# A change to a kernel

A Trainium2 kernel in raw Bass. Each change is traced through the code before it is run; then its result is given, and at the end why.

## The inputs

From the reference program:

~~~python
D_MODEL = 1024
BATCH = 1
SEQ = 256
DEPTH = 2
N_HEADS = 8
HEAD_DIM = D_MODEL // N_HEADS
ROT_DIM = HEAD_DIM // 4
ROPE_THETA = 500000.0
D_FF = ((8 * D_MODEL // 3 + 255) // 256) * 256
MOBA_BLOCK = 256
MOBA_TOPK = 3
MOBA_Q_CHUNK = 64
SB_Q_BLOCK = 128
N_A_LAYERS = DEPTH // 2
N_B_LAYERS = DEPTH - N_A_LAYERS
DEEPNORM_ALPHA = (2.0 * DEPTH) ** 0.25
DEEPNORM_BETA = (8.0 * DEPTH) ** -0.25
LN_EPS = 1e-5
N_SUB = 3
NEG_INF = -1e30
kernel_name = 'yoco_moba_stickbreak_macaron_deepnorm_adaln'
_drawn_inputs = setup_inputs
def setup_inputs(seed: int = 0) -> dict:
    key = jax.random.key(seed)
    ks = jax.random.split(key, 14)
    d, f = D_MODEL, D_FF
    nrm = jax.random.normal
    return {
        'x': nrm(ks[0], (BATCH, SEQ, d), jnp.float32),
        'c': nrm(ks[1], (BATCH, d), jnp.float32),
        'w_ada': nrm(ks[2], (DEPTH, d, 3 * N_SUB * d), jnp.float32) * (0.1 * d ** -0.5),
        'b_ada': nrm(ks[3], (DEPTH, 3 * N_SUB * d), jnp.float32) * 0.01,
        'ln_g': 1.0 + 0.02 * nrm(ks[4], (DEPTH, N_SUB, d), jnp.float32),
        'ln_b': 0.02 * nrm(ks[5], (DEPTH, N_SUB, d), jnp.float32),
        'w_ffn_in': nrm(ks[6], (DEPTH, 2, d, 2 * f), jnp.float32) * d ** -0.5,
        'w_ffn_out': nrm(ks[7], (DEPTH, 2, f, d), jnp.float32) * (f ** -0.5 * DEEPNORM_BETA),
        'w_qkv_a': nrm(ks[8], (N_A_LAYERS, d, 3 * d), jnp.float32) * d ** -0.5,
        'w_q_b': nrm(ks[9], (N_B_LAYERS, d, d), jnp.float32) * d ** -0.5,
        'w_kv_ada': nrm(ks[10], (d, 2 * d), jnp.float32) * (0.1 * d ** -0.5),
        'b_kv_ada': nrm(ks[11], (2 * d,), jnp.float32) * 0.01,
        'w_kv_b': nrm(ks[12], (d, 2 * d), jnp.float32) * d ** -0.5,
        'w_o': nrm(ks[13], (DEPTH, d, d), jnp.float32) * (d ** -0.5 * DEEPNORM_BETA),
    }
def setup_inputs(seed=0):
    import zlib
    import numpy as np
    out = dict(_drawn_inputs(seed))
    spreads = {}
    factors = {'b_ada': 8.0, 'b_kv_ada': 8.0}
    for name, (base, spread) in spreads.items():
        noise = np.random.default_rng([zlib.crc32(name.encode()), seed]).standard_normal(out[name].shape)
        drawn = base * np.exp(spread * noise) if base else spread * noise
        out[name] = __import__('jax').numpy.asarray(drawn.astype(out[name].dtype))
    for name, factor in factors.items():
        out[name] = (out[name] * factor).astype(out[name].dtype)
    return out
~~~

## The kernel

This version passes the check below. Parts that the changes do not touch are left out, as marked.

~~~python
from contextlib import ExitStack
import numpy as np
import concourse.bass as bass
from concourse import mybir
F32 = mybir.dt.float32
F32R = mybir.dt.float32r
BF16 = mybir.dt.bfloat16
ACT = mybir.ActivationFunctionType
ALU = mybir.AluOpType
AX = mybir.AxisListType
P = 128
D = 1024
SEQ = 256
KT = D // P
TT = SEQ // P
HEADS = 8
DH = D // HEADS
ROT = DH // 4
DFF = 2816
STEPS = DFF // 256
LOOPS = (STEPS - 3) // 2
DEPTH = 2
ALPHA = (2.0 * DEPTH) ** 0.25
EPS = 1e-5
SCALE = DH ** -0.5
CH = 2048
RAW = 6
STAGED = 8
SPL = 3
MODS = 9
FFN_CHUNKS = 3 * STEPS
N_FFN = [0] * 4
N_FFN[0] = 0
N_QKV = N_FFN[0] + FFN_CHUNKS
N_WO = [N_QKV + 12, 0]
N_FFN[1] = N_WO[0] + 4
N_KV = N_FFN[1] + FFN_CHUNKS
N_FFN[2] = N_KV + 8
N_Q = N_FFN[2] + FFN_CHUNKS
N_WO[1] = N_Q + 4
N_FFN[3] = N_WO[1] + 4
N_ALL = N_FFN[3] + FFN_CHUNKS
KV = 2
ORDER = [(0, 0), (0, 1), (0, 3), (0, 4), (0, 6), (0, 7), (0, 2), (0, 5),
         (KV, 0), (KV, 1), (1, 0), (1, 1), (0, 8),
         (1, 3), (1, 4), (1, 6), (1, 7), (1, 2), (1, 5), (1, 8)]
UNITS = len(ORDER)
BIAS_AT = [{0: 0, KV: MODS, 1: MODS + 2}[layer] + j for layer, j in ORDER]
def unit(layer, j):
    return ORDER.index((layer, j))
H_OF = [(unit(0, 0), unit(0, 1), None),
        (unit(0, 3), unit(0, 4), 0),
        (unit(0, 6), unit(0, 7), 1),
        (unit(KV, 0), unit(KV, 1), 2),
        (unit(1, 0), unit(1, 1), None),
        (unit(1, 3), unit(1, 4), 3),
        (unit(1, 6), unit(1, 7), 4)]
GATE_OF = [unit(0, 2), unit(0, 5), unit(0, 8), unit(1, 2), unit(1, 5), unit(1, 8)]
def kept(u):
    return sum(v not in GATE_OF for v in range(u + 1))
FIRST_UNIT = [unit(0, 3), unit(KV, 0), unit(1, 3), None]
START_PRODUCTS = (24, 24)
WAIT_PRODUCTS = (13, 6)
GATE_W = [0.5, 1.0, 0.5, 0.5, 1.0, 0.5]
C_ID, C_TRI, C_CAUSAL, C_STRICT, C_KEEP, C_COS, C_SIN, C_ROT = (
    0, 128, 256, 384, 512, 640, 896, 1152)
C_ALL = 1280
NORM_OF_FFN = [0, 2, 3, 5]
LAST_CHUNK = [N_FFN[0] + FFN_CHUNKS - 1, N_WO[0] + 3, N_FFN[1] + FFN_CHUNKS - 1,
              N_FFN[2] + FFN_CHUNKS - 1, N_WO[1] + 3, N_FFN[3] + FFN_CHUNKS - 1]
H_OF_FFN = [0, 2, 4, 6]
def build(nc, x, c, w_ada, b_ada, ln_g, ln_b, w_ffn_in, w_ffn_out, w_qkv_a, w_q_b,
          w_kv_ada, b_kv_ada, w_kv_b, w_o, consts, out):
    ctx = ExitStack()
    with ctx:
        def sb(name, shape, dt=F32):
            return ctx.enter_context(nc.sbuf_tensor(name, shape, dt))
        def sem(name):
            return ctx.enter_context(nc.semaphore(name))
        raw = sb("raw", [P, RAW, CH])
        w_hi = sb("w_hi", [P, SPL, CH], F32R)
        w_lo = sb("w_lo", [P, SPL, CH], F32R)
        ada = sb("ada", [P, 2, 2, 1024])
        acc = sb("acc", [P, 1024])
        bias0 = sb("bias0", [P, 1024])
        x_sb = sb("x_sb", [P, TT, D])
        hT_hi = sb("hT_hi", [P, KT, SEQ], F32R)
# ... lines 88 to 97 left out
        v_sb = sb("v_sb", [P, TT, D])
        cst = sb("cst", [P, C_ALL])
        modT = sb("modT", [P, UNITS, KT])
        coef = sb("coef", [P, len(H_OF), 2, KT])
        rowsT = sb("rowsT", [P, 256])
# ... lines 103 to 118 left out
        acc0 = tmp[:, 512:1536]
        ident = cst[:, C_ID:C_ID + P]
        tri = cst[:, C_TRI:C_TRI + P]
        causal = cst[:, C_CAUSAL:C_CAUSAL + P]
        strict = cst[:, C_STRICT:C_STRICT + P]
        keep = cst[:, C_KEEP:C_KEEP + P]
        ident_b, causal_b, strict_b = (masks[:, i, :] for i in range(3))
        cos_t = cst[0:ROT, C_COS:C_COS + SEQ]
        sin_t = cst[0:ROT, C_SIN:C_SIN + SEQ]
        rot_m = cst[0:ROT, C_ROT:C_ROT + P]
        silu_t = tmp[:, 0:512].rearrange("p (j t) -> p j t", j=2)
        a_full = tmp[:, 512:1024].rearrange("p (j t) -> p j t", j=2)
# ... lines 131 to 136 left out
        psum = ctx.enter_context(nc.psum_tensor("psum", [P, 8, 512], F32))
# ... lines 138 to 143 left out
        start_bank = [y[2:4], y[0:2]]
        raw_in = [sem(f"raw_in{i}") for i in range(RAW)]
        w_hi_ready = sem("w_hi_ready")
        w_lo_ready = sem("w_lo_ready")
        w_used = sem("w_used")
        ada_in = [sem(f"ada_in{i}") for i in range(2)]
        staged_in = [sem(f"staged_in{i}") for i in range(3)]
        bias_in = sem("bias_in")
        acc_steps = sem("acc_steps")
        unit_out = sem("unit_out")
        mod_ready = sem("mod_ready")
        second_half_kept = sem("second_half_kept")
        masks_ready = sem("masks_ready")
        cst_in = sem("cst_in")
        x_in = sem("x_in")
        c_in = sem("c_in")
        rows_in = sem("rows_in")
        set_up = sem("set_up")
        cond_ready = sem("cond_ready")
        rows_turned = sem("rows_turned")
# ... lines 164 to 181 left out
        sd_ready = sem("sd_ready")
        xn_ready = sem("xn_ready")
        centre_done = sem("centre_done")
        x_scaled_done = sem("x_scaled_done")
        x_ready = sem("x_ready")
        out_done = sem("out_done")
        proj_kept = sem("proj_kept")
        rot_ready = sem("rot_ready")
        rope_done = sem("rope_done")
        score_ready = sem("score_ready")
        nmax_ready = sem("nmax_ready")
        exp_done = sem("exp_done")
        prob_ready = sem("prob_ready")
        probT_ready = sem("probT_ready")
        probT_kept = sem("probT_kept")
        pv_ready = sem("pv_ready")
        yT_hi_ready = sem("yT_hi_ready")
        yT_lo_ready = sem("yT_lo_ready")
        z_ready = sem("z_ready")
        abs_done = sem("abs_done")
        expn_done = sem("expn_done")
        ln1p_done = sem("ln1p_done")
        keepsum_ready = sem("keepsum_ready")
        stick_ready = sem("stick_ready")
        weight_ready = sem("weight_ready")
        def bank_of(i):
            return start_bank if i == 0 else tr_bank
        block = ctx.enter_context(nc.Block())
        def rows_by_tile(w):
            return w.rearrange("(k p) n -> p k n", p=P)
        def ada_view(w):
            return w.rearrange("(p k) n -> p k n", k=8)
        def columns_chunk(w, start):
            return [rows_by_tile(w)[:, half * 4:half * 4 + 4, bass.ds(start, 256)] for half in range(2)]
        def inner_chunk(w, start):
            return [rows_by_tile(w)[:, :, bass.ds(start + half * DFF, P)] for half in range(2)]
        def rows_chunk(w, start):
            return [rows_by_tile(w[bass.ds(start + half * P, P), :]) for half in range(2)]
        def staged(m):
            if m < RAW:
                return raw[:, m, :].rearrange("p (k n) -> p k n", k=2), raw_in[m]
            return ada[:, m % 2, :, :], staged_in[m % 2]
        PROJ = ([(N_QKV + i, w_qkv_a[0], 256 * i) for i in range(12)],
                [(N_KV + i, w_kv_b, 256 * i) for i in range(8)],
                [(N_Q + i, w_q_b[0], 256 * i) for i in range(4)])
        @block.sync
        def _(sp):
            def load(n, halves, at=None):
                if at is not None or n >= RAW:
                    sp.wait_ge(w_lo_ready, n - RAW + 1 if at is None else at + (n - RAW + 1))
                else:
                    sp.wait_ge(acc_steps, 2 * n + 2)
                for half, src in enumerate(halves):
                    dst = raw[:, n % RAW, half * (CH // 2):(half + 1) * (CH // 2)]
                    sp.dma_start(dst.rearrange("p (k n) -> p k n", n=src.shape[2]), src).then_inc(raw_in[n % RAW], 16)
            def load_step(w_in, w_out, n, s, b=None):
                at, c = (None, 0) if b is None else (6 * b, 512 * b)
                load(n + 3 * s - 1, inner_chunk(w_in, c + 256 * s), at)
                load(n + 3 * s, inner_chunk(w_in, c + (256 * s + P)), at)
                load(n + 3 * s + 1, rows_chunk(w_out, c + 256 * (s - 1)), at)
            def load_ffn(f):
                w_in, w_out, n = w_ffn_in[f // 2, f % 2], w_ffn_out[f // 2, f % 2], N_FFN[f]
                load(n, inner_chunk(w_in, 0))
                load(n + 1, inner_chunk(w_in, P))
                peeled = 2 if f == 0 else 0
                for s in range(1, 1 + peeled):
                    load_step(w_in, w_out, n, s)
                if f == 0:
                    sp.dma_start(cst[:, P:], consts[:, P:]).then_inc(cst_in, 16)
                with sp.Fori(0, (STEPS - 1 - peeled) // 2) as b:
                    for s in (1 + peeled, 2 + peeled):
                        load_step(w_in, w_out, n, s, b)
                load(n + FFN_CHUNKS - 1, rows_chunk(w_out, DFF - 256))
            def load_wo(layer):
                for j in range(4):
                    load(N_WO[layer] + j, rows_chunk(w_o[layer], 256 * j))
            sp.dma_start(cond[:, :], c.rearrange("a (p k) -> p (a k)", k=8)).then_inc(c_in, 16)
            for m in range(STAGED):
                dst, landed = staged(m)
                src = ada_view(w_ada[0])[:, 2 * (m % 4):2 * (m % 4) + 2, D * (m // 4):D * (m // 4 + 1)]
                if m < STAGED - 1:
                    sp.dma_start(dst, src).then_inc(landed, 16)
                else:
                    sp.dma_start(dst[:, 0, :], src[:, 0, :]).then_inc(landed, 16)
                    sp.dma_start(dst[:, 1, :], src[:, 1, :]).then_inc(staged_in[2], 16)
                if m == 3:
                    sp.dma_start(cst[:, 0:P], consts[:, 0:P]).then_inc(cst_in, 16)
            for t in range(TT):
                sp.dma_start(x_sb[:, t, :], x[0, t * P:(t + 1) * P, :]).then_inc(x_in, 16)
            load_ffn(0)
            for n, w, at in PROJ[0]:
                load(n, columns_chunk(w, at))
            load_wo(0)
            load_ffn(1)
            for n, w, at in PROJ[1]:
                load(n, columns_chunk(w, at))
            load_ffn(2)
            for n, w, at in PROJ[2]:
                load(n, columns_chunk(w, at))
            load_wo(1)
            load_ffn(3)
            for t in range(TT):
                for half in range(2):
                    sp.wait_ge(x_ready, 2 * 5 + 2 * t + half + 1)
                    cols = slice(half * (D // 2), (half + 1) * (D // 2))
                    sp.dma_start(out[0, t * P:(t + 1) * P, cols], x_sb[:, t, cols]).then_inc(out_done, 16)
            sp.wait_ge(out_done, 64)
        @block.gpsimd
        def _(pool):
            def load_unit(u):
                layer, j = ORDER[u]
                w, b = (w_kv_ada, b_kv_ada) if layer == KV else (w_ada[layer], b_ada[layer])
                if u in GATE_OF:
                    g = GATE_OF.index(u)
                    if g:
                        pool.wait_ge(acc_steps, 8 * GATE_OF[g - 1] + 1)
                    else:
                        pool.wait_ge(set_up, 1)
                    pool.dma_start(bias0[0:1, :], b[j * D:(j + 1) * D].rearrange("(a n) -> a n", a=1))\
                        .then_inc(bias_in, 16)
                for q in range(4):
                    pool.wait_ge(acc_steps, 8 * u + 2 * q - 2)
                    pool.dma_start(ada[:, q % 2, :, :],
                                   ada_view(w)[:, 2 * q:2 * q + 2, j * D:(j + 1) * D])\
                        .then_inc(ada_in[q % 2], 16)
            for u in range(STAGED // 4, UNITS):
                load_unit(u)
        @block.scalar
        def _(act):
            def split_hi(n, at=0, turn=0):
                act.wait_ge(raw_in[n % RAW], 32 * (n // RAW + 1) + 16 + 32 * turn)
                if n >= SPL:
                    act.wait_ge(w_used, n + at - SPL + 1)
                nc.scalar.activation(w_hi[:, n % SPL, :], raw[:, n % RAW, :], ACT.Copy).then_inc(w_hi_ready, 1)
            def silu(f, n, s, t, at=0):
                act.wait_ge(w_used, (n + 3 * s - 1 if s else n) + t + 1 + at)
                nc.scalar.activation(silu_t[:, t, :], gu[t][:, 0:SEQ], ACT.Silu).then_inc(silu_ready, 1)
            def inner_hi(f, s, t, turn=0):
                act.wait_ge(a_ready, 2 * STEPS * f + 2 * s + t + 1 + 4 * turn)
                nc.scalar.activation(a_hi[:, s % 2, t, :], a_full[:, t, :], ACT.Copy).then_inc(a_hi_ready, 1)
            def ffn_step(f, n, s, at=0, turn=0):
                for t in range(2):
                    silu(f, n, s, t, at)
                    split_hi(n + 3 * s + 2 + t, at, turn)
                    inner_hi(f, s, t, turn)
                split_hi(n + 3 * s + 4, at, turn)
            def ffn(f):
                first_unit = FIRST_UNIT[f]
                n = N_FFN[f]
                ffn_step(f, n, 0)
                with act.Fori(0, LOOPS) as b:
                    for s in (1, 2):
                        ffn_step(f, n, s, at=6 * b, turn=b)
                    if first_unit is not None:
                        keep_unit(b + first_unit)
                load_ln_rows(NORM_OF_FFN[f])
                ffn_step(f, n, STEPS - 2)
                s = STEPS - 1
                silu(f, n, s, 0)
                split_hi(n + 3 * s + 2)
                inner_hi(f, s, 0)
                silu(f, n, s, 1)
                if f < 3:
                    split_hi(n + 3 * s + 3)
                inner_hi(f, s, 1)
                nc.scalar.preload_act_table(ACT.Sqrt)
                keep_gate(NORM_OF_FFN[f])
            def keep_unit(u, tiles=KT):
                act.wait_ge(unit_out, u + 1)
                for k in range(tiles):
                    src = misc[k // 4][:, (k % 4) * P:(k % 4 + 1) * P]
                    last = nc.scalar.activation(src, src, ACT.Copy,
                                                accum_out=modT[:, bass.ds(u, 1), k:k + 1].rearrange("p a k -> p (a k)"))
                last.then_inc(mod_ready, 1)
            def load_ln_rows(i):
                if i:
                    act.wait_ge(x_ready, 2 * i)
                act.dma_start(g_row[:, :], ln_g[i // 3, i % 3, :].partition_broadcast(P)).then_inc(ln_row_in, 16)
                act.dma_start(b_row[:, :], ln_b[i // 3, i % 3, :].partition_broadcast(P)).then_inc(ln_row_in, 16)
            def keep_gate(i):
                act.wait_ge(unit_out, GATE_OF[i] + 1)
                nc.scalar.activation(gate[:, :], misc2, ACT.Copy, scale=-GATE_W[i], bias=GATE_W[i])\
                  .then_inc(gate_ready, 1)
            def h_modulate(i, t, hi_too=False):
                act.wait_ge(turned, 4 * i + 2 * t + 1)
                act.wait_ge(coef_ready, i + 1)
                for k in range(KT // 2):
                    last = nc.scalar.activation(h_fulls[t][:, k, :], bank_of(i)[t][0][:, k * P:(k + 1) * P], ACT.Identity,
                                                scale=coef[:, i, 0, k:k + 1], bias=coef[:, i, 1, k:k + 1])
                    if t == 1 and k % 2 == 1:
                        last.then_inc(h_act, 1)
                        if hi_too:
# ... lines 374 to 379 left out
            def h_hi(i, t):
                if t == 1:
                    for pair in range(4):
                        h_hi_pair(i, pair)
                    return
                act.wait_ge(h_act, 3 * i + 1)
                nc.scalar.activation(hT_hi[:, 0:4, 0:P], h_fulls[0][:, 0:4, :], ACT.Copy).then_inc(h_hi_ready, 1)
                act.wait_ge(h_dve, 3 * i + 1)
                nc.scalar.activation(hT_hi[:, 4:8, 0:P], h_fulls[0][:, 4:8, :], ACT.Copy).then_inc(h_hi_ready, 1)
            def h_hi_pair(i, pair):
                act.wait_ge(h_act if pair < 2 else h_dve, 3 * i + 2 + pair % 2)
                k = 2 * pair
                nc.scalar.activation(hT_hi[:, k:k + 2, P:SEQ], h_fulls[1][:, k:k + 2, :], ACT.Copy)\
                  .then_inc(h_hi_ready, 1)
            def deviation(i, t):
                act.wait_ge(mean_ready, 2 * i + t + 1)
                nc.scalar.activation(y_tok[t], z[:, t, :], ACT.Square, bias=nmean[:, t:t + 1],
                                     accum_out=sq[:, t:t + 1]).then_inc(sq_ready, 1)
                act.wait_ge(sq_ready, 2 * i + t + 1)
                nc.scalar.activation(sd[:, t:t + 1], sq[:, t:t + 1], ACT.Sqrt, scale=1.0 / D, bias=eps_t[:, 0:1])\
                  .then_inc(sd_ready, 1)
            def norm(i, h, last_chunk):
                deviation(i, 0)
                h_modulate(h, 0)
                deviation(i, 1)
                h_hi(h, 0)
                h_modulate(h, 1, hi_too=True)
                split_hi(last_chunk + 2)
            def keep_yT(layer, h):
                act.wait_ge(pv_ready, HEADS * layer + h + 1)
                nc.scalar.activation(hT_hi[:, h, :], gu[h % 2][:, 0:SEQ], ACT.Copy).then_inc(yT_hi_ready, 1)
            nc.scalar.preload_act_table(ACT.Silu)
            for r, w in enumerate((ln_g, ln_b)):
                act.dma_start(tmp[0:48, r * P:(r + 1) * P], w.rearrange("l s (k p) -> (l s k) p", p=P))\
                   .then_inc(rows_in, 16)
            for block_, row, b, first, rows in ((0, 0, b_ada[0], 0, 72), (0, 72, b_kv_ada, 0, 8),
                                                (1, 0, b_kv_ada, 8, 8), (1, 8, b_ada[1], 0, 72)):
                act.dma_start(tmp[row:row + rows, (2 + block_) * P:(3 + block_) * P],
                              b.rearrange("(k p) -> k p", p=P)[first:first + rows, :]).then_inc(rows_in, 16)
# ... lines 419 to 430 left out
            norm(0, 1, LAST_CHUNK[0])
            n = N_QKV
            for i in range(8):
                split_hi(n + i + 2)
# ... lines 435 to 442 left out
            def keep_v(i):
                act.wait_ge(w_used, n + 8 + i + 1)
                nc.scalar.activation(v_sb[:, :, 256 * i:256 * i + 256],
                                     gu[i % 2].rearrange("p (t n) -> p t n", t=2), ACT.Copy).then_inc(proj_kept, 1)
            def soft_exp(h):
                act.wait_ge(nmax_ready, h + 1)
                if h >= 2:
                    act.wait_ge(probT_ready, h - 1)
                nc.scalar.activation(prob[:, h % 2, 0:P], y[h % 2][:, 0:P], ACT.Exp, scale=SCALE,
                                     bias=nmx[:, h, 0:1], accum_out=rs[:, h, 0:1])
                nc.scalar.activation(prob[:, h % 2, P:384], y[h % 2][:, P:384], ACT.Exp, scale=SCALE,
                                     bias=nmx[:, h, 1:2], accum_out=rs[:, h, 1:2]).then_inc(exp_done, 1)
            def keep_probT(h):
                act.wait_ge(probT_ready, h + 1)
                nc.scalar.activation(qT[:, h, :], y[2 + h % 2][:, 0:SEQ], ACT.Copy)
                nc.scalar.activation(kT[:, h, 0:P], y[2 + h % 2][:, SEQ:384], ACT.Copy).then_inc(probT_kept, 1)
# ... lines 459 to 467 left out
            keep_gate(1)
            split_hi(N_WO[0] + 2)
            keep_yT(0, 4)
            keep_yT(0, 5)
            split_hi(N_WO[0] + 3)
            keep_yT(0, 6)
            keep_yT(0, 7)
            split_hi(N_WO[0] + 4)
            nc.scalar.preload_act_table(ACT.Sqrt)
            norm(1, 2, LAST_CHUNK[1])
# ... lines 478 to 481 left out
            for i in range(8):
# ... lines 483 to 492 left out
                if i < 4:
                    nc.scalar.activation(kT[:, 2 * i:2 * i + 2, :], gu[i % 2].rearrange("p (h t) -> p h t", h=2),
                                         ACT.Copy).then_inc(proj_kept, 1)
                else:
                    nc.scalar.activation(v_sb[:, :, 256 * (i - 4):256 * (i - 4) + 256],
                                         gu[i % 2].rearrange("p (t n) -> p t n", t=2), ACT.Copy)\
# ... lines 499 to 502 left out
            nc.scalar.preload_act_table_set("natural_log_exp_and_others")
            n = N_Q
            def stick_logs(h):
                act.wait_ge(z_ready, h + 1)
                if h >= 4:
                    act.wait_ge(pv_ready, HEADS + h - 3)
                nc.scalar.activation(stick[:, h % 4, :], y[h % 4][:, 0:384], ACT.Abs).then_inc(abs_done, 1)
                act.wait_ge(abs_done, h + 1)
                nc.scalar.activation(stick[:, h % 4, :], stick[:, h % 4, :], ACT.Exp, scale=-1.0).then_inc(expn_done, 1)
                act.wait_ge(expn_done, h + 1)
                nc.scalar.activation(stick[:, h % 4, :], stick[:, h % 4, :], ACT.Ln, bias=1.0).then_inc(ln1p_done, 1)
            def stick_weights(h):
                act.wait_ge(stick_ready, h + 1)
                nc.scalar.activation(stick[:, h % 4, :], y[h % 4][:, 0:384], ACT.Exp).then_inc(weight_ready, 1)
# ... lines 517 to 528 left out
            for h in range(2, HEADS + 3):
# ... lines 530 to 535 left out
                if h == HEADS:
                    split_hi(N_WO[1] + 1)
                if h == HEADS + 2:
                    split_hi(N_WO[1] + 2)
# ... lines 540 to 549 left out
        def _(dve):
            steps = [0]
            def own(instruction):
                steps[0] += 1
                instruction.then_inc(dve_step, 1)
                dve.wait_ge(dve_step, steps[0])
            def split_lo(n, at=0):
                dve.wait_ge(w_hi_ready, n + at + 1)
                nc.vector.tensor_tensor(w_lo[:, n % SPL, :], raw[:, n % RAW, :], w_hi[:, n % SPL, :].bitcast(F32),
                                        ALU.subtract).then_inc(w_lo_ready, 1)
            def accumulate(u, q, gate_i=None):
                sums = acc[:, :]
                if isinstance(u, int) and u < STAGED // 4:
# ... lines 563 to 566 left out
                else:
                    src = ada[:, q % 2, :, :]
                    dve.wait_ge(ada_in[q % 2], 32 * u + (16 * (q // 2) + 16 - 8 * STAGED))
                    if q == 0:
                        dve.wait_ge(unit_out, u)
                for r in range(2):
# ... lines 573 to 575 left out
                    if q == 0 and r == 0:
                        if gate_i is None:
                            nc.vector.tensor_scalar(sums, src[:, r, :], factor, None, ALU.mult).then_inc(acc_steps, 1)
                            continue
                        dve.wait_ge(bias_in, 16 * gate_i + 16)
                        base = bias0[:, :]
                    else:
                        dve.wait_ge(acc_steps, 8 * u + 2 * q + r)
                        base = sums
                    nc.vector.scalar_tensor_tensor(out=sums, in0=src[:, r, :], scalar=factor, in1=base,
                                                   op0=ALU.mult, op1=ALU.add).then_inc(acc_steps, 1)
            def coefficients(i):
                shift, scale, norm_i = H_OF[i]
# ... lines 589 to 603 left out
            def inner(f, s, t, turn=0):
                dve.wait_ge(silu_ready, 2 * STEPS * f + 2 * s + t + 1 + 4 * turn)
                nc.vector.tensor_tensor(a_full[:, t, :], gu[t][:, SEQ:2 * SEQ], silu_t[:, t, :], ALU.mult)\
                  .then_inc(a_ready, 1)
            def inner_lo(f, s, t, turn=0):
                dve.wait_ge(a_hi_ready, 2 * STEPS * f + 2 * s + t + 1 + 4 * turn)
                nc.vector.tensor_tensor(a_lo[:, s % 2, t, :], a_full[:, t, :], a_hi[:, s % 2, t, :].bitcast(F32),
                                        ALU.subtract).then_inc(a_lo_ready, 1)
            def ffn_step(f, n, s, at=0, turn=0, u=None, parts=((), (), ()), gate_i=None):
                for t in range(2):
                    inner(f, s, t, turn)
                    for q in parts[t]:
                        accumulate(u, q, gate_i)
                    split_lo(n + 3 * s + 2 + t, at)
                    inner_lo(f, s, t, turn)
                for q in parts[2]:
                    accumulate(u, q, gate_i)
                split_lo(n + 3 * s + 4, at)
# ... lines 622 to 659 left out
            def h_lo_half(i, half):
                dve.wait_ge(h_hi_ready, 6 * i + half + 1)
                nc.vector.tensor_tensor(hT_lo[:, 4 * half:4 * half + 4, 0:P],
                                        h_fulls[0][:, 4 * half:4 * half + 4, :],
                                        hT_hi[:, 4 * half:4 * half + 4, 0:P].bitcast(F32),
                                        ALU.subtract).then_inc(h_lo_ready, 1)
            def h_lo_pair(i, pair):
                dve.wait_ge(h_hi_ready, 6 * i + 2 + pair + 1)
                k = 2 * pair
                nc.vector.tensor_tensor(hT_lo[:, k:k + 2, P:SEQ], h_fulls[1][:, k:k + 2, :],
                                        hT_hi[:, k:k + 2, P:SEQ].bitcast(F32), ALU.subtract).then_inc(h_lo_ready, 1)
            def residual(t, c0, width, part):
                cols = slice(c0, c0 + width)
                own(nc.vector.tensor_tensor(z[:, t, cols], y_tok[t][:, cols], gate[:, cols], ALU.mult))
                own(nc.vector.scalar_tensor_tensor(out=z[:, t, cols], in0=x_sb[:, t, cols], scalar=ALPHA,
                                                   in1=z[:, t, cols], op0=ALU.mult, op1=ALU.add,
                                                   accum_out=total[:, part:part + 1]))
            def residual_first(i):
                dve.wait_ge(gate_ready, i + 1)
                dve.wait_ge(y_ready, 2 * i + 1)
                residual(0, 0, D, 0)
                nc.vector.tensor_scalar(nmean[:, 0:1], total[:, 0:1], -1.0 / D, None, ALU.mult).then_inc(mean_ready, 1)
                dve.wait_ge(y_ready, 2 * i + 2)
                residual(1, 0, D // 2, 1)
            def residual_second(i):
                dve.wait_ge(w_used, LAST_CHUNK[i] + 1)
                residual(1, D // 2, D // 2, 2)
                nc.vector.tensor_scalar(nmean[:, 1:2], total[:, 1:2], total[:, 2:3], -1.0 / D, ALU.add, ALU.mult)\
                  .then_inc(mean_ready, 1)
            def normalise(i, t):
                dve.wait_ge(sd_ready, 2 * i + t + 1)
                own(nc.vector.reciprocal(rstd[:, t:t + 1], sd[:, t:t + 1]))
                for half in range(2):
                    part = z[:, t, half * (D // 2):(half + 1) * (D // 2)]
                    nc.vector.tensor_scalar(part, part, nmean[:, t:t + 1], rstd[:, t:t + 1],
                                            ALU.add, ALU.mult).then_inc(xn_ready, 1)
            def x_scaled(i, t):
                dve.wait_ge(ln_row_in, 32 * (i + 1))
                dve.wait_ge(xn_ready, 4 * i + 2 * t + 2)
                nc.vector.tensor_tensor(x_sb[:, t, :], z[:, t, :], g_row[:, :], ALU.mult).then_inc(x_scaled_done, 1)
            def x_shifted(i, t):
                dve.wait_ge(x_scaled_done, 2 * i + t + 1)
                nc.vector.tensor_tensor(x_sb[:, t, :], x_sb[:, t, :], b_row[:, :], ALU.add).then_inc(x_ready, 1)
# ... lines 703 to 715 left out
            def last_norm(i):
                def centred(t):
                    nc.vector.scalar_tensor_tensor(out=x_sb[:, t, :], in0=z[:, t, :], scalar=nmean[:, t:t + 1],
                                                   in1=g_row[:, :], op0=ALU.add, op1=ALU.mult).then_inc(centre_done, 1)
                def scaled(t):
                    dve.wait_ge(sd_ready, 2 * i + t + 1)
                    own(nc.vector.reciprocal(rstd[:, t:t + 1], sd[:, t:t + 1]))
                    dve.wait_ge(centre_done, t + 1)
                    for half in range(2):
                        cols = slice(half * (D // 2), (half + 1) * (D // 2))
                        nc.vector.scalar_tensor_tensor(out=x_sb[:, t, cols], in0=x_sb[:, t, cols],
                                                       scalar=rstd[:, t:t + 1], in1=b_row[:, cols],
                                                       op0=ALU.mult, op1=ALU.add).then_inc(x_ready, 1)
# ... lines 729 to 736 left out
                scaled(1)
            def keep_yT(layer, h):
                dve.wait_ge(yT_hi_ready, HEADS * layer + h + 1)
                nc.vector.tensor_tensor(hT_lo[:, h, :], gu[h % 2][:, 0:SEQ], hT_hi[:, h, :].bitcast(F32),
                                        ALU.subtract).then_inc(yT_lo_ready, 1)
            def keep_second_half(u):
                dve.wait_ge(unit_out, u + 1)
                nc.vector.reduce_sum(modT[:, u, KT // 2:KT], misc[1].rearrange("p (k n) -> p k n", n=P), AX.X)\
                  .then_inc(second_half_kept, 1)
            nc.vector.memset(eps_t[:, :], EPS)
            nc.vector.memset(neg_ones[:, :], -1.0)
            nc.vector.memset(zeros[:, :], 0.0)
            nc.vector.memset(bias0[:, :], 0.0).then_inc(set_up, 1)
            dve.wait_ge(cond_ready, 1)
            for u in range(2):
# ... lines 752 to 771 left out
            def rope(i):
                side = (qT, kT)[i // 4][0:ROT, 2 * (i % 4):2 * (i % 4) + 2, :]
                two = [ROT, 2, SEQ]
                dve.wait_ge(rot_ready, i + 1)
                if i:
                    dve.wait_ge(rope_done, i)
                own(nc.vector.tensor_tensor(rope_t.rearrange("p (h t) -> p h t", h=2),
                                            misc[i % 2][0:ROT, :].rearrange("p (h t) -> p h t", h=2),
                                            sin_t.unsqueeze(1).to_broadcast(two), ALU.mult))
                own(nc.vector.tensor_tensor(side, side, cos_t.unsqueeze(1).to_broadcast(two), ALU.mult))
                nc.vector.tensor_tensor(side, side, rope_t.rearrange("p (h t) -> p h t", h=2), ALU.add)\
                  .then_inc(rope_done, 1)
            for i in range(8):
# ... lines 785 to 787 left out
                if i == 0:
                    dve.wait_ge(cst_in, 32)
                    for m, mask in enumerate((ident, causal, strict)):
                        last = nc.vector.tensor_copy(masks[:, m, :], mask)
# ... lines 792 to 794 left out
            def soft_max(h):
                dve.wait_ge(score_ready, h + 1)
                nc.vector.reduce_max(mx[:, h, 0:1], y[h % 2][:, 0:P], AX.X)
                own(nc.vector.reduce_max(mx[:, h, 1:2], y[h % 2][:, P:384], AX.X))
                nc.vector.tensor_scalar(nmx[:, h, :], mx[:, h, :], -SCALE, None, ALU.mult).then_inc(nmax_ready, 1)
            def soft_scale(h):
                dve.wait_ge(exp_done, h + 1)
                own(nc.vector.reciprocal(rinv[:, h, :], rs[:, h, :]))
                nc.vector.tensor_scalar(prob[:, h % 2, 0:P], prob[:, h % 2, 0:P], rinv[:, h, 0:1], None, ALU.mult)
                nc.vector.tensor_scalar(prob[:, h % 2, P:384], prob[:, h % 2, P:384], rinv[:, h, 1:2], None,
                                        ALU.mult).then_inc(prob_ready, 1)
# ... lines 806 to 844 left out
            def stick_sums(h):
                dve.wait_ge(ln1p_done, h + 1)
                if h >= 2:
                    dve.wait_ge(stick_ready, h - 1)
                own(nc.vector.scalar_tensor_tensor(out=sp_t[:, h % 2, :], in0=y[h % 4][:, 0:384], scalar=0.0,
                                                   in1=stick[:, h % 4, :], op0=ALU.max, op1=ALU.add))
                nc.vector.tensor_tensor(sp_t[:, h % 2, 0:P], sp_t[:, h % 2, 0:P], keep, ALU.mult)
                nc.vector.tensor_tensor(sp_t[:, h % 2, SEQ:384], sp_t[:, h % 2, SEQ:384], keep, ALU.mult)\
                  .then_inc(keepsum_ready, 1)
# ... lines 854 to 872 left out
        def _(pe):
            def three(dst, stat, mov, start, stop):
                (s_hi, s_lo), (m_hi, m_lo) = stat, mov
                nc.tensor.matmul(dst, s_hi, m_hi, start=start, stop=False)
                nc.tensor.matmul(dst, s_hi, m_lo, start=False, stop=False)
                return nc.tensor.matmul(dst, s_lo, m_hi, start=False, stop=stop)
            def w_cols(n, k, j, inner):
                at, width = (j * 1024 + k * P if inner else k * 256 + j * P), P
                return w_hi[:, n % SPL, at:at + width], w_lo[:, n % SPL, at:at + width]
            def w_wide(n, k):
                at = k * 256
                return w_hi[:, n % SPL, at:at + 256], w_lo[:, n % SPL, at:at + 256]
            def w_rows(n, j, half):
                at = j * 1024 + half * 512
                return w_hi[:, n % SPL, at:at + 512], w_lo[:, n % SPL, at:at + 512]
            def h_all(k):
                return hT_hi[:, k, :], hT_lo[:, k, :]
            def h_tok(k, t):
                return hT_hi[:, k, t * P:(t + 1) * P], hT_lo[:, k, t * P:(t + 1) * P]
            def turn_tile(src, t, ready=None, banks=tr_bank):
                for k in range(KT):
                    if ready and k % 4 == 0:
                        pe.wait_ge(ready[0], ready[1] + k // 4)
                    last = nc.tensor.transpose(banks[t][k // 4][:, (k % 4) * P:(k % 4 + 1) * P],
                                               src[:, t, k * P:(k + 1) * P], ident)
                    if k % 4 == 3:
                        last.then_inc(turned, 1)
            def turn_unit(u, sums=acc):
                pe.wait_ge(acc_steps, 8 * u + 8)
                for k in range(KT):
                    last = nc.tensor.transpose(misc[k // 4][:, (k % 4) * P:(k % 4 + 1) * P],
                                               sums[:, k * P:(k + 1) * P], ident)
                last.then_inc(unit_out, 1)
            def spread_gate(i):
                pe.wait_ge(acc_steps, 8 * GATE_OF[i] + 8)
                for half in range(2):
                    last = nc.tensor.matmul(misc[half], neg_ones[:, :], acc[:, half * 512:(half + 1) * 512],
                                            start=True, stop=True)
                last.then_inc(unit_out, 1)
            def columns_out(n, dst, inner=False, at=0, h=None):
                pe.wait_ge(w_lo_ready, n + at + 1)
                for j in range(2):
                    for k in range(KT):
                        if h is not None and j == 0 and k % 2 == 0:
                            pe.wait_ge(h_lo_ready, 6 * h + (2, 3, 5, 6)[k // 2])
                        last = three(dst[:, j * SEQ:(j + 1) * SEQ], w_cols(n, k, j, inner), h_all(k),
                                     k == 0, k == KT - 1)
                last.then_inc(w_used, 1)
            def tokens_out(n, dst, signal_first=False):
                pe.wait_ge(w_lo_ready, n + 1)
                for t in range(TT):
                    for k in range(KT):
                        last = three(dst[:, t * 256:(t + 1) * 256], h_tok(k, t), w_wide(n, k),
                                     k == 0, k == KT - 1)
                    if t == 0 and signal_first:
                        last.then_inc(kv_tile_done, 1)
                last.then_inc(w_used, 1)
            def clear(bank):
                nc.tensor.matmul(bank, zeros[:, 0:P], zeros[:, :], start=True, stop=False)
            def stay_busy(times):
                for _ in range(times):
                    nc.tensor.matmul(gu[0], zeros[:, 0:P], zeros[:, :], start=True, stop=True)
            def first_pair(n, h, src, ready, inner=False):
                if src is not None:
                    for t in range(TT):
                        turn_tile(src, t, ready(t))
                        if inner and t == 1:
                            clear(y[2])
                            clear(y[3])
                        stay_busy(WAIT_PRODUCTS[t] - (2 if inner and t == 1 else 0))
                for c in range(2):
                    if c == 1 and n == N_FFN[2]:
                        pe.wait_ge(proj_kept, 20)
                    columns_out(n + c, gu[c], inner, h=None if c else h)
            def add_rows(n, operand, t, first=False, last=False, halves=(0, 1)):
                for j in range(2):
                    hi, lo = operand(j, t)
                    for half in halves:
                        m = w_rows(n, j, half)
                        dst = y[2 * t + half]
                        nc.tensor.matmul(dst, hi, m[0], start=first and j == 0, stop=False)
                        nc.tensor.matmul(dst, hi, m[1], start=False, stop=False)
                        end = nc.tensor.matmul(dst, lo, m[0], start=False, stop=last and j == 1)
                return end
            def last_pair(n, operands, waits):
                for c in range(2):
                    pe.wait_ge(w_lo_ready, n + c + 1)
                    pe.wait_ge(*waits[c])
                    end = add_rows(n + c, operands[c], 0, last=c == 1)
# ... lines 962 to 969 left out
            def in_tile(f, n, s, t, at=0, turn=0):
                pe.wait_ge(a_ready, 2 * STEPS * f + 2 * s + t - 1 + 4 * turn)
                columns_out(n + 3 * s - 1 + t, gu[t], inner=True, at=at)
            def inner(s):
                return lambda j, t: (a_hi[:, s % 2, j, t * P:(t + 1) * P], a_lo[:, s % 2, j, t * P:(t + 1) * P])
            def inner_done(f, s, turn=0):
                return a_lo_ready, 2 * STEPS * f + 2 * s + 2 + 4 * turn
            def ffn_out(f, n, s, at=0, turn=0):
                pe.wait_ge(*inner_done(f, s, turn))
                pe.wait_ge(w_lo_ready, n + 3 * s + 4 + at + 1)
                add_rows(n + 3 * s + 4, inner(s), 0)
                add_rows(n + 3 * s + 4, inner(s), 1).then_inc(w_used, 1)
            def ffn(f, src, ready):
# ... lines 983 to 996 left out
                for t in range(2):
                    in_tile(f, n, STEPS - 1, t)
                pe.wait_ge(mod_ready, kept(GATE_OF[NORM_OF_FFN[f]]))
                spread_gate(NORM_OF_FFN[f])
                last_pair(n + FFN_CHUNKS - 2, (inner(STEPS - 2), inner(STEPS - 1)),
                          (inner_done(f, STEPS - 2), inner_done(f, STEPS - 1)))
            def normed(i):
                return lambda t: (xn_ready, 4 * i + 2 * t + 1)
            def weigh_values(layer, h, first, second):
                if layer == 0:
                    pe.wait_ge(probT_kept, h + 1)
                if h >= 2:
                    pe.wait_ge(yT_lo_ready, HEADS * layer + h - 1)
                nc.tensor.matmul(gu[h % 2][:, 0:SEQ], v_sb[:, 0, h * DH:(h + 1) * DH], first, start=True, stop=False)
                nc.tensor.matmul(gu[h % 2][:, P:SEQ], v_sb[:, 1, h * DH:(h + 1) * DH], second, start=False, stop=True)\
                  .then_inc(pv_ready, 1)
            def heads_pair(j):
                return lambda jj, t: h_tok(2 * j + jj, t)
            def output_rows(layer, j):
                pe.wait_ge(yT_lo_ready, HEADS * layer + 2 * j + 2)
                pe.wait_ge(w_lo_ready, N_WO[layer] + j + 1)
                add_rows(N_WO[layer] + j, heads_pair(j), 0, first=j == 0)
                add_rows(N_WO[layer] + j, heads_pair(j), 1, first=j == 0).then_inc(w_used, 1)
            def output_end(layer):
                last_pair(N_WO[layer] + 2, (heads_pair(2), heads_pair(3)),
                          ((yT_lo_ready, HEADS * layer + 6), (yT_lo_ready, HEADS * layer + 8)))
            pe.wait_ge(set_up, 1)
            pe.wait_ge(cst_in, 16)
            pe.wait_ge(rows_in, 96)
            for r in range(2):
# ... lines 1027 to 1043 left out
            def rotate(i):
                pe.wait_ge(proj_kept, i + 1)
                if i >= 2:
                    pe.wait_ge(rope_done, i - 1)
                nc.tensor.matmul(misc[i % 2], rot_m,
                                 (qT, kT)[i // 4][0:ROT, 2 * (i % 4):2 * (i % 4) + 2, :].rearrange("p h t -> p (h t)"),
                                 start=True, stop=True).then_inc(rot_ready, 1)
            first_pair(N_QKV, 1, z, normed(0))
            pe.wait_ge(cst_in, 32)
            rotate(0)
            for i in range(2, 8):
# ... lines 1055 to 1057 left out
            def scores(h):
                pe.wait_ge(rope_done, 4 + h // 2 + 1)
                if h >= 2:
                    pe.wait_ge(exp_done, h - 1)
                s = y[h % 2]
                nc.tensor.matmul(s[:, 0:P], qT[:, h, 0:P], kT[:, h, 0:P], start=True, stop=False)
                nc.tensor.matmul(s[:, 0:P], ident_b, causal_b, start=False, stop=True)
                nc.tensor.matmul(s[:, P:384], qT[:, h, P:SEQ], kT[:, h, :], start=True, stop=False)
                nc.tensor.matmul(s[:, SEQ:384], ident_b, causal_b, start=False, stop=True).then_inc(score_ready, 1)
            def turn_probs(h):
                pe.wait_ge(prob_ready, h + 1)
                if h >= 2:
                    pe.wait_ge(probT_kept, h - 1)
                for b in range(3):
                    last = nc.tensor.transpose(y[2 + h % 2][:, b * P:(b + 1) * P], prob[:, h % 2, b * P:(b + 1) * P],
                                               ident)
                last.then_inc(probT_ready, 1)
            def values_out(i):
                pe.wait_ge(proj_kept, 8 + i - 1)
                tokens_out(N_QKV + 8 + i, gu[i % 2])
# ... lines 1078 to 1110 left out
            def stick_scores(h):
                s = y[h % 4]
                nc.tensor.matmul(s[:, 0:SEQ], kT[:, h, 0:P], qT[:, h, :], start=True, stop=True)
                nc.tensor.matmul(s[:, SEQ:384], kT[:, h, P:SEQ], qT[:, h, P:SEQ], start=False, stop=True,
                                 skip_group_check=True).then_inc(z_ready, 1)
            def stick_log_weights(h):
                pe.wait_ge(keepsum_ready, h + 1)
                s, first, second = y[h % 4], sp_t[:, h % 2, 0:SEQ], sp_t[:, h % 2, SEQ:384]
                for dst, stat, mov in ((s[:, 0:SEQ], tri, first), (s[:, P:SEQ], neg_ones[:, :], second),
                                       (s[:, SEQ:384], tri, second), (s[:, 0:P], ident_b, strict_b),
                                       (s[:, SEQ:384], ident_b, strict_b)):
                    last = nc.tensor.matmul(dst, stat, mov, start=False, stop=True, skip_group_check=True)
                last.then_inc(stick_ready, 1)
# ... lines 1124 to 1144 left out
_INS = ["x", "c", "w_ada", "b_ada", "ln_g", "ln_b", "w_ffn_in", "w_ffn_out", "w_qkv_a", "w_q_b",
# ... lines 1146 to 1164 left out
def kernel(**inputs):
# ... lines 1166 to 1169 left out
    for name in _INS:
        a = np.ascontiguousarray(inputs[name])
        arrays["in_" + name] = a
        args.append(nc.dram_tensor("in_" + name, a.shape, mybir.dt.from_np(a.dtype), kind="ExternalInput").ap())
    arrays["in_consts"] = shape_constants()
    args.append(nc.dram_tensor("in_consts", (P, C_ALL), F32, kind="ExternalInput").ap())
    args.append(nc.dram_tensor("out", (1, SEQ, D), F32, kind="ExternalOutput").ap())
# ... lines 1177 to 1180 left out
~~~

## The check

Each version is built for the chip and then run in the instruction-level simulator with its race detector on. The run must end, and the outputs must be finite and agree with the reference within bounds. A version can fail by a data race, a semaphore race, a deadlock, NaN or inf, wrong values, a read of memory that it has not written, or a refusal by the build. The simulator fills memory that was never written with NaN and refuses most reads of bytes that still belong to an earlier tile.

## Change 1, to the kernel above

~~~diff
--- before.py
+++ after.py
@@ -224,33 +224,60 @@
         PROJ = ([(N_QKV + i, w_qkv_a[0], 256 * i) for i in range(12)],
                 [(N_KV + i, w_kv_b, 256 * i) for i in range(8)],
                 [(N_Q + i, w_q_b[0], 256 * i) for i in range(4)])
+        taken = {}
+        for f in range(4):
+            steps = [(1 + 2 * b + i, ((1, 1, 0))) for b in range(LOOPS) for i in range(2)] if FIRST_UNIT[f] is not None else []
+            for s, counts in steps + [(STEPS - 2, (2, 1, 1))]:
+                for i in range(3):
+                    taken[N_FFN[f] + 3 * s + 2 + i] = counts[i]
+        for i in range(2, 6):
+            taken[N_QKV + i + 3] = 1
+        taken[N_Q + 4] = 2
+        taken[N_WO[1] + 1] = 2
         @block.sync
         def _(sp):
-            def load(n, halves, at=None):
-                if at is not None or n >= RAW:
-                    sp.wait_ge(w_lo_ready, n - RAW + 1 if at is None else at + (n - RAW + 1))
+            filled = [4 * (STAGED // 4)]
+            def load_quarter(u, q):
+                layer, j = ORDER[u]
+                w, b = (w_kv_ada, b_kv_ada) if layer == KV else (w_ada[layer], b_ada[layer])
+                if u in GATE_OF and q == 0:
+                    g = GATE_OF.index(u)
+                    if g:
+                        sp.wait_ge(acc_steps, 8 * GATE_OF[g - 1] + 1)
+                    else:
+                        sp.wait_ge(set_up, 1)
+                    sp.dma_start(bias0[0:1, :], b[j * D:(j + 1) * D].rearrange("(a n) -> a n", a=1))\
+                        .then_inc(bias_in, 16)
+                sp.wait_ge(acc_steps, 8 * u + 2 * q - 2)
+                sp.dma_start(ada[:, q % 2, :, :], ada_view(w)[:, 2 * q:2 * q + 2, j * D:(j + 1) * D])\
+                    .then_inc(ada_in[q % 2], 16)
+            def refill(n):
+                done = 4 * (STAGED // 4) + sum(c for m, c in taken.items() if m <= n - RAW)
+                while filled[0] < min(done + 2, 4 * UNITS):
+                    load_quarter(filled[0] // 4, filled[0] % 4)
+                    filled[0] += 1
+            def load(n, halves):
+                if n >= RAW:
+                    sp.wait_ge(w_lo_ready, n - RAW + 1)
                 else:
                     sp.wait_ge(acc_steps, 2 * n + 2)
                 for half, src in enumerate(halves):
                     dst = raw[:, n % RAW, half * (CH // 2):(half + 1) * (CH // 2)]
                     sp.dma_start(dst.rearrange("p (k n) -> p k n", n=src.shape[2]), src).then_inc(raw_in[n % RAW], 16)
-            def load_step(w_in, w_out, n, s, b=None):
-                at, c = (None, 0) if b is None else (6 * b, 512 * b)
-                load(n + 3 * s - 1, inner_chunk(w_in, c + 256 * s), at)
-                load(n + 3 * s, inner_chunk(w_in, c + (256 * s + P)), at)
-                load(n + 3 * s + 1, rows_chunk(w_out, c + 256 * (s - 1)), at)
+                if n >= RAW - 1:
+                    refill(n)
+            def load_step(w_in, w_out, n, s):
+                load(n + 3 * s - 1, inner_chunk(w_in, 256 * s))
+                load(n + 3 * s, inner_chunk(w_in, (256 * s + P)))
+                load(n + 3 * s + 1, rows_chunk(w_out, 256 * (s - 1)))
             def load_ffn(f):
                 w_in, w_out, n = w_ffn_in[f // 2, f % 2], w_ffn_out[f // 2, f % 2], N_FFN[f]
                 load(n, inner_chunk(w_in, 0))
                 load(n + 1, inner_chunk(w_in, P))
-                peeled = 2 if f == 0 else 0
-                for s in range(1, 1 + peeled):
+                for s in range(1, STEPS):
                     load_step(w_in, w_out, n, s)
-                if f == 0:
-                    sp.dma_start(cst[:, P:], consts[:, P:]).then_inc(cst_in, 16)
-                with sp.Fori(0, (STEPS - 1 - peeled) // 2) as b:
-                    for s in (1 + peeled, 2 + peeled):
-                        load_step(w_in, w_out, n, s, b)
+                    if f == 0 and s == 2:
+                        sp.dma_start(cst[:, P:], consts[:, P:]).then_inc(cst_in, 16)
                 load(n + FFN_CHUNKS - 1, rows_chunk(w_out, DFF - 256))
             def load_wo(layer):
                 for j in range(4):
@@ -280,32 +307,13 @@
                 load(n, columns_chunk(w, at))
             load_wo(1)
             load_ffn(3)
+            refill(N_ALL + RAW)
             for t in range(TT):
                 for half in range(2):
                     sp.wait_ge(x_ready, 2 * 5 + 2 * t + half + 1)
                     cols = slice(half * (D // 2), (half + 1) * (D // 2))
                     sp.dma_start(out[0, t * P:(t + 1) * P, cols], x_sb[:, t, cols]).then_inc(out_done, 16)
             sp.wait_ge(out_done, 64)
-        @block.gpsimd
-        def _(pool):
-            def load_unit(u):
-                layer, j = ORDER[u]
-                w, b = (w_kv_ada, b_kv_ada) if layer == KV else (w_ada[layer], b_ada[layer])
-                if u in GATE_OF:
-                    g = GATE_OF.index(u)
-                    if g:
-                        pool.wait_ge(acc_steps, 8 * GATE_OF[g - 1] + 1)
-                    else:
-                        pool.wait_ge(set_up, 1)
-                    pool.dma_start(bias0[0:1, :], b[j * D:(j + 1) * D].rearrange("(a n) -> a n", a=1))\
-                        .then_inc(bias_in, 16)
-                for q in range(4):
-                    pool.wait_ge(acc_steps, 8 * u + 2 * q - 2)
-                    pool.dma_start(ada[:, q % 2, :, :],
-                                   ada_view(w)[:, 2 * q:2 * q + 2, j * D:(j + 1) * D])\
-                        .then_inc(ada_in[q % 2], 16)
-            for u in range(STAGED // 4, UNITS):
-                load_unit(u)
         @block.scalar
         def _(act):
             def split_hi(n, at=0, turn=0):
~~~

### Trace

1. The diff, hunk by hunk.
   - Hunk 1a adds a Python dictionary `taken` at build level, from chunk number to a count of ada quarters. It touches no memory.
   - Hunk 1b adds `filled`, `load_quarter` and `refill` on the SP queue. These write `bias0[0:1, :]` and `ada[:, q % 2]`, wait on `acc_steps` and `set_up`, and increment `bias_in` and `ada_in`.
   - Hunk 1c takes `at` out of `load`. The SP `Fori` becomes a Python loop over s = 1..10, and each load with n >= 5 is followed by `refill(n)`.
   - Hunk 2 adds `refill(N_ALL + RAW)` and removes the gpsimd block.

2. Unrolled weight loads. For f = 0 the old code peeled s = 1, 2, then ran four trips over s = 3, 4 with `6 * b` chunks and `512 * b` columns. At b = 3, s = 4 the effective step is 10. The new `range(1, STEPS)` gives 1..10, starting at chunk n+2 and ending at n+31, with `load(n + FFN_CHUNKS - 1)` at n+32. For f > 0 the old five trips over s = 1, 2 also cover 1..10. Slots match because 6b is a multiple of RAW = 6. The wait `w_lo_ready >= n - RAW + 1` equals the old `at + (n - RAW + 1)`. The second constants DMA still follows chunk 7, which keeps `cst_in` reaching 32.

3. Names. Does a build-level loop variable or a local hide something needed? `c` in `sum(c for m, c in ...)` is local to the generator, so `cond` still loads from the input `c`. `b` is local to `load_quarter` and to the comprehension. The new `steps` is shadowed by the list local to the vector function. Nothing printed reads the build-level `f`, `s` or `i`. Closed.

4. Total of `taken`. LOOPS = (11-3)//2 = 4, so for f = 0, 1, 2 there are 8 steps of 2 quarters plus 4 at s = 9: 20 each, 60 in all. f = 3 adds 4, QKV adds 4, and `N_Q + 4` = `N_WO[1]` with `N_WO[1] + 1` adds 4. That is 72, and 8 + 72 = 80 = 4 * UNITS. By units: FFN0 takes 2..6, QKV takes 7, FFN1 takes 8..12, FFN2 takes 13..17, attention 1 takes 18, FFN3 takes 19. Keys do not collide: QKV uses N_QKV+5..8, and FFN0 ends at 31 < 33. `FIRST_UNIT` = 2, 8, 13 agrees.

5. Meaning of a count. The vector `ffn_step` runs `accumulate` for `parts[t]`, then `split_lo(n + 3 * s + 2 + t, at)`, and `parts[2]` before `split_lo(n + 3 * s + 4, at)`. In `ffn_step` a quarter counted at chunk m is thus accumulated before `w_lo_ready` reaches m+1. The values passed as `parts`, and the accumulate calls in the attention phases, are in left-out lines and are not guessed at.

6. Slot safety without the counts. Number quarters Q = 4u+q. `load_quarter` waits for `acc_steps >= 8u + 2q - 2` = 2Q-2, so quarters 0..Q-2 are finished, Q-2 being the previous user of `ada[:, q % 2]`. Q = 8 waits for 14 (staged quarter 6 read) and Q = 9 waits for 16 (quarter 7 read). Q = 79 waits for 156 (quarter 77 read). The overwrite is ordered by a real wait, whatever `taken` says.

7. Counts of `ada_in`. The reader waits `32u + 16*(q//2) + 16 - 64`: u=2, q=0 gives 16; u=2, q=2 gives 32; u=19, q=3 gives 576. Slot 1 gets 36 DMAs of 16, which is 576. Can two DMAs in flight share one semaphore? The next DMA on a slot needs quarter Q-2 accumulated, hence landed, so no. The Trainium skill's DMA page warns that completion is not FIFO on an issuing engine and that a shared semaphore can be met by a later DMA. Here only one per semaphore is outstanding, and weights use `raw_in`.

8. `bias0`. Unit 6 waits for `set_up`, after the memset. Unit 7 waits for `acc_steps >= 49`, the first step of unit 6, which is the one that reads `bias0`. Unit 19 waits for 8*18+1 = 145. `bias_in` is waited for at 16*gate_i+16, and each gate adds 16. A [1, 1024] DRAM-to-SBUF copy in one dtype is a plain copy, which the DMA page allows from SP.

9. Can SP block before weights that the vector engine needs? At load 5 the wait is `acc_steps >= 12`; `refill(5)` has done = 8 and fetches quarters 8 and 9, waiting for 14 and 16. Those steps use staged quarters, all issued earlier along with x, c and the first constants. Later, `refill(n)` loads Q only when Q < done+2, so Q-2 belongs to a chunk <= n-6 already covered by `load(n)`'s wait. With counts as in step 5 the extra wait closes at once.

10. Can the vector engine need a quarter that SP has not reached? Q is issued after load m'+6, where m' is the chunk of Q-2. That load and all before it need at most `w_lo_ready` = m'+1. A deadlock would need Q and Q-2 in the same chunk, meaning three in one chunk; the maximum count is 2.
    - First: Q=8, 9 after load 5, used before splits 5 and 6. Q=10 (chunk 8) has m'=5, issued after load 11, needing `w_lo_ready` 6.
    - Middle: FFN0's s=9 puts 24, 25 at chunk 29, 26 at 30, 27 at 31. Q=28 follows load 36, needing 31, and is used before split N_QKV+5 = 38.
    - Attention 1: Q=72 has Q-2=70 at N_FFN[2]+30, so it follows N_Q+3. Q=74, 75 follow load N_Q+10, which needs split N_WO[1] done, and are counted before split N_WO[1]+1.
    - Last: Q=76 has Q-2=74 at N_WO[1]+1, so it follows N_FFN[3]+3. Q=78 would need load N_FFN[3]+35, which does not exist as the last is +32. `refill(N_ALL + RAW)` closes it: after the last load, SP waits only for `acc_steps` 154 and 156, issues 78 and 79, and proceeds to the output.

11. What if the left-out accumulate order differs? A quarter accumulated somewhat later only holds SP, with up to six chunks already issued. Short of a delay past those six chunks, a hang needs a quarter consumed at least one split earlier than `taken` says, next to its Q-2. That matters most at `N_WO[1]`, where all four quarters before one split would hang. The printed lines do not show that arrangement, and the counts in `taken` there are 2 and 2.

12. Removed block. Its waits on `set_up`, `acc_steps` and the gate term all reappear in `load_quarter`. No printed line waits for anything else that Pool did. SP's other duties, `x_ready` and `out_done >= 64`, are intact: four output DMAs give 64.

13. Weighing. Data ordering is held by waits identical to the removed ones. The riskiest new access is the quarter fetch placed behind weight loads on one in-order queue, above all Q = 74, 75 and the tail 78, 79. The first is closed by `load`'s `w_lo_ready` wait together with the 2/2 counts, the second by `refill(N_ALL + RAW)`. What remains is a deadlock if an unseen accumulate position disagrees with `taken`. The forecast is a pass.

Verdict before the run: it passes the check (chance of passing: 85 in 100).

### Result

The version passed the check. It also gave the right result on a Trainium2 chip.

## Why change 1 passed

A near version deadlocked:

~~~text
DeadlockException: Deadlock detected!
simulate(): machine quiescent with 51 timeline(s) still parked — deadlock:
  core 0 I-1950: parked on SemWait { wait: SyncWait { sync_type: semaphore, id: 136, ant_name: Some("a_ready"), wait_mode: sem_ge_imm, wait_value: Some(87), wait_reg: None }, receive_overhead_ns: 8 }
  core 0 I-3344: parked on SemWait { wait: SyncWait { sync_type: semaphore, id: 109, ant_name: Some("ada_in0"), wait_mode: sem_ge_imm, wait_value: Some(576), wait_reg: None }, receive_overhead_ns: 11 }
[cut]
~~~

From that version to this one:

~~~diff
--- before.py
+++ after.py
@@ -308,4 +308,5 @@
             load_wo(1)
             load_ffn(3)
+            refill(N_ALL + RAW)
             for t in range(TT):
                 for half in range(2):
~~~

It could most easily have broken at the tail. `refill(n)` issues quarters until `filled[0]` reaches `done + 2`, so up to number `done + 1`, counting only chunks `m <= n - RAW`. The last load of the kernel is chunk N_FFN[3]+32, so it counts through N_FFN[3]+26. The last four quarters are counted at +29 (two), +30 and +31, so `done` stays at 76 and only quarters up to 77 are issued. `refill(N_ALL + RAW)` issues 78 and 79, waiting for `acc_steps` 154 and 156, before the output waits.

The near version lacks exactly that line. Its message shows `ada_in0` parked at 576. The vector wait `32 * u + (16 * (q // 2) + 16 - 8 * STAGED)` gives 608 + 32 - 64 = 576 for u = 19, q = 2, which is quarter 78. The `a_ready` wait of 87 fits `inner_hi` at f = 3, s = 10, t = 0 (66 + 20 + 1). The likely reading is that the vector engine stopped in step 9 after raising `a_ready` to 86; the engine behind each id is not printed.

The deciding rule comes from the code: each quarter must be issued, at a point in the SP stream that does not depend on that quarter. Earlier quarters meet it because quarter Q follows a load that needs only the split of the chunk counting Q-2.

The trace in hindsight. The forecast was right. Step 10 decided it: quarter 78 would need load N_FFN[3]+35, which does not exist, and the tail `refill` supplies it. The near run confirms this at `ada_in0` 576. Steps 5, 10 and 11 rested on left-out lines, namely the `parts` values and the calls to `accumulate` in the attention phases. The pass settles the doubt that an earlier consumption at N_WO[1] would hang, at least as far as no deadlock arises; it does not show the exact positions. The chip result is reported separately and agrees.

To carry over. When loads from a separate queue are merged into another engine's in-order stream with a lag of several chunks, check that the last items are still issued after the final chunk and before the closing waits, and that no item sits behind a load that needs it.
